# A change to a kernel

A Trainium2 kernel in Tile. Each change is traced through the code before it is run; then its result is given, and at the end why.

## The inputs

From the reference program:

~~~python
D_MODEL = 1024
BATCH = 1
SEQ = 1024
DEPTH = 1
EPS = 1e-6
A_HEAD_DIM = 64
A_HEADS_PER_GROUP = 4
A_GROUPS = ((128, 1), (512, 4), (2048, 16))
A_HEADS = A_HEADS_PER_GROUP * len(A_GROUPS)
A_WIDTH = A_HEADS * A_HEAD_DIM
A_OUT = A_HEADS_PER_GROUP * A_HEAD_DIM
A_ROT_DIM = A_HEAD_DIM // 4
A_ROPE_THETA = 500000.0
B_HEADS = 8
B_NOPE = 64
B_ROPE = 32
B_QK = B_NOPE + B_ROPE
B_V = 64
B_Q_RANK = 512
B_KV_RANK = 256
B_ROPE_THETA = 10000.0
B_BLOCK = 128
B_OUT = B_HEADS * B_V
D_FF = 4 * D_MODEL
IN_A = 3 * A_WIDTH
IN_B = B_Q_RANK + B_KV_RANK + B_ROPE
IN_G = 2 * D_MODEL
IN_TOTAL = IN_A + IN_B + IN_G
kernel_name = "hybrid_dilated_swa_mla_block"
_drawn_inputs = setup_inputs
def setup_inputs(seed: int = 0) -> dict:
    key = jax.random.key(seed)
    ks = jax.random.split(key, 18)
    f = jnp.float32
    def w(k, shape):
        return jax.random.normal(k, shape, f) * (shape[0] ** -0.5)
    def gain(k, n):
        return 1.0 + 0.05 * jax.random.normal(k, (n,), f)
    return {
        "x": jax.random.normal(ks[0], (BATCH, SEQ, D_MODEL), f),
        "norm_mix_pre": gain(ks[1], D_MODEL),
        "w_in": w(ks[2], (D_MODEL, IN_TOTAL)),
        "b_gate": 0.02 * jax.random.normal(ks[3], (IN_G,), f),
        "mla_q_norm": gain(ks[4], B_Q_RANK),
        "mla_w_uq": w(ks[5], (B_Q_RANK, B_HEADS * B_QK)),
        "mla_kv_norm": gain(ks[6], B_KV_RANK),
        "mla_w_ukv": w(ks[7], (B_KV_RANK, B_HEADS * (B_NOPE + B_V))),
        "w_o_a": w(ks[8], (A_OUT, D_MODEL)),
        "w_o_b": w(ks[9], (B_OUT, D_MODEL)),
        "w_out": w(ks[10], (D_MODEL, D_MODEL)),
        "norm_mix_post": gain(ks[11], D_MODEL),
        "norm_mlp_pre": gain(ks[12], D_MODEL),
        "w_ff1": w(ks[13], (D_MODEL, D_FF)),
        "w_ff2": w(ks[14], (D_FF, D_MODEL)),
        "norm_mlp_post": gain(ks[15], D_MODEL),
    }
def setup_inputs(seed=0):
    import zlib
    import numpy as np
    out = dict(_drawn_inputs(seed))
    spreads = {}
    factors = {'b_gate': 8.0}
    for name, (base, spread) in spreads.items():
        noise = np.random.default_rng([zlib.crc32(name.encode()), seed]).standard_normal(out[name].shape)
        drawn = base * np.exp(spread * noise) if base else spread * noise
        out[name] = __import__('jax').numpy.asarray(drawn.astype(out[name].dtype))
    for name, factor in factors.items():
        out[name] = (out[name] * factor).astype(out[name].dtype)
    return out
~~~

## The kernel

This version passes the check below. Parts that the changes do not touch are left out, as marked.

~~~python
from contextlib import ExitStack
from itertools import chain
import numpy as np
import concourse.bass as bass
import concourse.tile as tile
from concourse import mybir
from concourse.masks import make_identity
from concourse._compat import with_exitstack
F32 = mybir.dt.float32
F32R = mybir.dt.float32r
AF = mybir.ActivationFunctionType
ALU = mybir.AluOpType
AX = mybir.AxisListType
P = 128
S = 1024
D = 1024
KT = D // P
TT = S // P
# ... lines 19 to 24 left out
QR, KVR, ROPE = 512, 256, 32
BH, BQK, BV = 8, 96, 64
# ... lines 27 to 49 left out
def tile_hybrid_block(ctx: ExitStack, tc: tile.TileContext, a: dict):
    nc = tc.nc
    V, C, G, PE, SP = nc.vector, nc.scalar, nc.gpsimd, nc.tensor, nc.sync
    def pool(stack, name, side="left", **kw):
        return stack.enter_context(tc.tile_pool(name=name, bufs=1, side=side, reuse_waits="tile", **kw))
    def psum_pool(stack, name):
        return stack.enter_context(tc.tile_pool(name=name, bufs=1, space=bass.MemoryType.PSUM, reuse_waits="tile"))
    ctx.enter_context(tc.manual_schedule())
    const = pool(ctx, "const")
    dram = ctx.enter_context(tc.tile_pool(name="dram", bufs=1, space=bass.MemoryType.DRAM))
# ... lines 60 to 67 left out
    def bank(name, tag="n", bufs=None):
        return ps[0].tile([P, 512], F32, tag=tag, name=name, bufs=bufs or nbank[tag])
    def split(hi, lo, src, sub=None):
        C.copy(hi, src)
        (sub or V).tensor_sub(lo, src, f32(hi))
    def mm3(out, lhs, rhs, first, last):
        (lh, ll), (rh, rl) = lhs, rhs
        PE.matmul(out, lh, rh, start=first, stop=False)
        PE.matmul(out, lh, rl, start=False, stop=False)
        PE.matmul(out, ll, rh, start=False, stop=last)
    class Seven:
# ... lines 79 to 92 left out
        def times(self, out, u, name, b, first, last, cols=None):
            wh, wl = self.ops.pop((name, u)) if cols is None or cols[1] == 512 else self.ops[name, u]
            for k in range(4):
                c = slice(k * P, (k + 1) * P)
                bh, bl = self.b[b](k)
                if cols:
                    bh, bl = [x[:, slice(*cols)] for x in (bh, bl)]
                PE.matmul(out, wh[:, c], bh, start=first and k == 0, stop=False, skip_group_check=True)
                PE.matmul(out, wh[:, c], bl, start=False, stop=False, skip_group_check=True)
                PE.matmul(out, wl[:, c], bh, start=False, stop=k == 3, skip_group_check=True)
        def p1(self, u):
            z = bank("ps_z1", "n", self.n1)
            self.times(z, u, "a11", "b11", True, True)
            self.s1[u] = [z]
        def keep1(self, u):
            self.s1[u].append(self.work())
            C.copy(self.s1[u][1], self.s1[u][0])
        def p2(self, u):
            self.times(self.s1[u][0], u, "a12", "b21", False, True)
        def sums(self, u, new=None, eng=None):
            a11, _, a21, a22 = self.blocks(u)
# ... lines 114 to 121 left out
        def all_parts(self, u, x):
            if x:
                self.take(u, "a11", self.raw[u, 0][:, :512])
            s1, s2 = self.sums(u)
            yield
            self.sum_parts(u, s1, s2)
            yield
            if x:
                self.take(u, "a12", self.raw[u, 0][:, 512:])
            yield from self.late_parts(u, s2)
        def late_parts(self, u, s2, *eng):
# ... lines 133 to 136 left out
            yield
            self.take(u, "s3", s3, *eng)
            self.take(u, "s4", s4)
            yield
            self.take(u, "a22", a22)
            yield
        def unit(self, u, x, late=False):
# ... lines 144 to 147 left out
            zc, zb = bank("ps_zc", "b" if late else "c", self.nz), bank("ps_zb", "b", self.nz)
            if late:
                self.times(zc[:, :384], u, "s1", "t1", True, True, (0, 384))
# ... lines 151 to 153 left out
            yield
            if late:
                self.times(zc[:, 384:], u, "s1", "t1", False, True, (384, 512))
            else:
                self.times(zc, u, "s1", "t1", True, True)
# ... lines 159 to 163 left out
            yield
# ... lines 165 to 167 left out
            yield
            self.times(zc, u, "s4", "b22", False, True)
            V.tensor_add(u2, u2, zc)
            self.rest(u, 0, 1, u2)
            yield
# ... lines 173 to 175 left out
            yield
    HD = KT // 2
    gpre = const.tile([P, KT], F32, name="gpre")
    SP.dma_start(gpre, a["g_pre"])
    ident = const.tile([P, P], F32, name="ident")
    make_identity(nc, ident)
    mhalf = const.tile([P, TT], F32, name="mhalf")
    G.memset(mhalf, 0.5)
    C.activation(mhalf, mhalf, AF.Copy, scale=-1.0)
# ... lines 185 to 190 left out
    rq = const.tile([P, TT], F32, name="rq")
    r1 = const.tile([P, TT], F32, name="r1")
    r2 = const.tile([P, TT], F32, name="r2")
    kpe = const.tile([P, TT, ROPE], F32, name="kpe")
    def rsqrt(out, v):
        G.tensor_tensor(out, v, mhalf[:, :v.shape[1]], op=ALU.pow)
    vd = dram.tile([S, 6 * 192], F32, name="vd")
    rx = [dram.tile([192, S], F32, name=f"rx{i}") for i in range(2)]
    nx = dram.tile([1152, S], F32, name="nx")
    lat = [dram.tile([P, S], F32, name=f"lat{i}") for i in range(6)]
    st_oA, st_oB = ExitStack(), ExitStack()
    oA_pool = pool(st_oA, "oA", "right")
    oA = oA_pool.tile([P, 2, S], F32, name="oA")
    oA4 = [oA[:, i, c:c + 512] for i in range(2) for c in (0, 512)]
    st_x = ExitStack()
    X = {}
    def open_x(*names):
# ... lines 208 to 214 stand in the diff
    ptS = pool(st_p, "ptS")
    pwk = pool(st_p, "pwk")
    pop = pool(st_p, "pop")
    st_0 = ExitStack()
    p0 = pool(st_0, "p0", "right")
    xrow = [p0.tile([P, D], F32, name=f"xrow{t}") for t in range(TT)]
    rbc = p0.tile([P, 2, 512], F32, name="rbc")
    vos = oA.rearrange("p k t -> p (k t)")
    G.memset(vos[:, :1728], 1.0)
    def fetch_p(src):
        raw = praw.tile([P, 1024], F32, tag="raw", name="raw_p", bufs=4)[:, :src.shape[-1]]
        SP.dma_start(raw, src)
        return raw
    def op_p(src, sub=G):
        n = src.shape[-1]
        hi, lo = [pop.tile([P, 512], F32R, tag="op", name="op_p", bufs=17)[:, :n] for _ in range(2)]
        split(hi, lo, src, sub)
        return hi, lo
    def work_p():
        return oA4.pop() if last_unit else pwk.tile([P, 512], F32, tag="wk", name="wk", bufs=16)
    def tmp_p():
        return ptS.tile([P, 512], F32, tag="tS", name="tS_p", bufs=8)
    halves = [slice(0, 512), slice(512, S)]
# ... lines 238 to 243 left out
    def parts_v(i, m, eng=G):
        n = NV[i]
        raw = wv.pop((i, m))
        return [op_p(raw[:, c:c + n], e) for c, e in ((0, eng), (n, G))]
    row = lambda t: SP.dma_start(xrow[t], a["x"][t * P:(t + 1) * P, :])
    for k in range(KT):
        xraw.append([work_p() for _ in halves])
        for j, h in enumerate(halves):
            SP.dma_start(xraw[k][j], a["xT"][k * P:(k + 1) * P, h])
# ... lines 253 to 259 left out
    SP.dma_start(bgate, a["b_gate"])
    SP.dma_start(glat, a["g_lat"])
    ss = const.tile([P, TT], F32, name="ss")
    def square(t):
        if t % 2:
            C.activation(xrow[t], xrow[t], AF.Square, accum_out=ss[:, t:t + 1])
        else:
            V.tensor_tensor_reduce(out=xrow[t], in0=xrow[t], in1=xrow[t], scale=1.0, scalar=0.0,
                                   op0=ALU.mult, op1=ALU.add, accum_out=ss[:, t:t + 1])
    w1, w2 = [], []
    for k in range(KT):
        i, kk = divmod(k, HD)
        for j in range(2):
            hi, lo = X[QUARTER[i, j]]
            C.activation(hi[:, kk], xraw[k][j], AF.Copy, scale=gpre[:, k:k + 1])
# ... lines 275 to 284 left out
    def project(tiles, out, w, n):
        for k in range(KT):
            for t in tiles:
                hi, lo = X[QUARTER[k // HD, t // HD]]
                c = slice(t % HD * P, t % HD * P + P)
                mm3(out[t][:, :n], (hi[:, k % HD, c], lo[:, k % HD, c]), w[k], k == 0, k == KT - 1)
    def store_v(t, pp, i, scale):
        vo = vos[:, t % 3 * 576:t % 3 * 576 + 576]
        v4 = vo.rearrange("p (c u d) -> p c u d", c=3, u=3)
        C.activation(v4[:, :, 0:3:2, :], pp[:, :384].rearrange("p (c e d) -> p c e d", c=3, e=2), AF.Copy, scale=scale)
        SP.dma_start(vd[t * P:(t + 1) * P, i * 576:i * 576 + 576], vo)
    out1 = [bank("ps_v", tag, 2 if tag == "n" else 3) for tag in "nnbbbccc"]
# ... lines 297 to 303 left out
    for j in range(2):
        pr = bank("ps_r", "n", 2)
        for t in range(4):
            PE.transpose(pr[:, t * P:(t + 1) * P], r[:, 4 * j + t:4 * j + t + 1].to_broadcast([P, P]), ident)
        V.tensor_copy(rbc[:, j], pr)
    for t in range(2, TT):
        store_v(t, out1[t], 0, r[:, t:t + 1])
    out2 = {t: bank("ps_v", tag, 3) for t, tag in zip(range(4), "bbbc")}
    project(range(4), out2, w2, NV[1])
    for j in (1, 0):
# ... lines 314 to 316 left out
        for k in range(KT):
            hi, lo = X[QUARTER[k // HD, j]]
            split(hi[:, k % HD], lo[:, k % HD], xraw[k][j], G)
    st_0.close()
    open_x("t4", "t3", "t2")
    out2.update({t: bank("ps_v", tag, 2 if tag == "n" else 3) for t, tag in zip(range(4, TT), "nncc")})
    project(range(4, TT), out2, w2, NV[1])
    def store_2(t, scale):
        store_v(t, out2[t], 1, scale)
        C.activation(kpe[:, t, :], out2[t][:, 384:416], AF.Copy, scale=scale)
    NU = 17
    proj = Seven(lambda u, e: fetch_p(a["w_p"][2 * u + e]), {n: (lambda k, n=n: (X[n][0][:, k], X[n][1][:, k]))
                  for n in ("b11", "b21", "b22", "t1", "t2", "t3", "t4")},
# ... lines 330 to 333 left out
    for kk in range(HD):
        (b11, b12), (b21, b22) = [xraw[k] for k in (kk, kk + HD)]
        t1 = tmp_p()
# ... lines 337 to 361 left out
    done, leave = {}, []
    def put(u, e, j, z):
        tok = halves[j]
# ... lines 365 to 381 left out
        if u < 6:
            n = (2 * (u - 2) + e) * P
            SP.dma_start(nx[n:n + P, tok], z)
        elif u < 9:
            i = min(u - 6, 1)
            if u < 8 and e == j:
                C.activation(sums[i][j], z, AF.Square)
            else:
                s_ = work_p()
                C.activation(s_, z, AF.Square)
                G.tensor_add(sums[i][j], sums[i][j], s_)
            n = 2 * (u - 6) + e
            V.tensor_scalar(z, z, glat[:, n:n + 1], None, op0=ALU.mult)
            SP.dma_start(lat[n][:, tok], z)
        else:
            if last_unit:
                leave.append((zg[2 * (u - 9) + e][:, tok], z))
            else:
                SP.dma_start(zg[2 * (u - 9) + e][:, tok], z)
    def put_first(u, z):
        o = work_p()
        C.copy(o, z)
        put(u, 0, 0, o)
    proj.work, proj.first, proj.rest = work_p, put_first, put
    def mean_square(i, rank, out):
        pp = bank("ps_st", "c", 3)
        for t in range(TT):
            PE.matmul(pp[:, t:t + 1], sums[i][t // 4][:, t % 4 * P:t % 4 * P + P], ones, start=True, stop=True)
            yield
        V.tensor_scalar(out, pp[:, :TT], 1.0 / rank, EPS, op0=ALU.mult, op1=ALU.add)
# ... lines 412 to 415 left out
    for _ in proj.all_parts(0, False):
# ... lines 417 to 419 left out
    for u in range(NU):
# ... lines 421 to 425 left out
        for _ in proj.unit(u, u >= 2):
            next(more, None)
            for _ in range(2):
# ... lines 429 to 431 left out
        if u == 9:
            stats = chain(mean_square(0, KVR, rkv), mean_square(1, QR, rq))
# ... lines 434 to 440 left out
    pb = pool(stB, "pb", "right")
    stA = ExitStack()
    pqk = pool(stA, "pqk", "right")
    pa = pool(stA, "pa", "right")
    pmask = pool(stA, "pmask", "right")
    stR = ExitStack()
    pr_ = pool(stR, "pr", "right")
    st_w = ExitStack()
    pw = pool(st_w, "pw")
# ... lines 450 to 453 left out
    def fetch(src, rp=pw, bufs=4):
        raw = rp.tile([P, 1024], F32, tag="raw", name="raw", bufs=bufs)
        m = src.shape[-1]
        SP.dma_start(raw[:, :m], src)
        return raw[:, :m]
    def parts(raw, tag="W", size=768, bufs=8, sub=G):
        m = raw.shape[-1]
        hi = pw.tile([P, size], F32R, tag=tag, name=f"{tag}h", bufs=bufs)
        lo = pw.tile([P, size], F32R, tag=tag, name=f"{tag}l", bufs=bufs)
        split(hi[:, :m], lo[:, :m], raw, sub)
        return hi, lo
    def parts_g(raw, sub=G):
        return parts(raw, "wg", 1024, 4, sub)
# ... lines 467 to 475 left out
    def load_qk(j, g):
        for s_, (d, tag) in enumerate(((QT, "Q"), (KTt, "K"))):
            t_ = pqk.tile([HA + 1, S], F32, tag=tag, name=tag, bufs=5)
            d[j, g] = t_
            u = 6 * j + 3 * s_ + g
            for i in range(2):
                SP.dma_start(t_[8 * i:8 * i + 8], rx[i][8 * u:8 * u + 8])
            SP.dma_start(t_[16:HA], nx[48 * u:48 * u + 48])
        soon.append(lambda: G.memset(KTt[j, g][HA:HA + 1], -1.0))
    def load_v(g, pr):
        t_ = pa.tile([P, TT, 192], F32, tag="v", name="v", bufs=3)
        vt[g, pr] = t_
        c = (2 * g + pr) * 192
        src = vd[:, c:c + 192]
        if g == 0:
            SP.dma_start(t_, src.rearrange("(b p) c -> p b c", p=P))
        elif g == 1:
            src = src.rearrange("(h p d) c -> p d h c", h=2, d=4)
            for d in range(4):
                SP.dma_start(t_[:, 2 * d:2 * d + 2], src[:, d])
        else:
            SP.dma_start(t_, src.rearrange("(p b) c -> p b c", b=TT))
# ... lines 498 to 517 stand in the diff
        (V.tensor_copy if j or g else C.copy)(qh, QT[j, g][0:HA])
        C.copy(kh, KTt[j, g][0:HA])
        return qh, kh
    w_uq = [fetch(a["w_uq"][:, k * 768:k * 768 + 768]) for k in range(4)]
    fetch_q(0)
    madd, padd, p01 = [pmask.tile([P, n], F32, name=f"mask{i}") for i, n in enumerate((256, P, P))]
    ropes = p1.tile([P, S], F32, name="ropes")
    cb, sb = [ropes[:, c:c + 256].rearrange("p (t c) -> p t c", t=TT) for c in (0, 256)]
    r_ = [ropes[:, c:c + 128].rearrange("p (t c) -> p t c", c=32) for c in (512, 640, 768, 896)]
    spare = [r_[:2], r_[2:]]
    SP.dma_start(madd, a["band_add"])
    load_qk(0, 1)
    fetch_q(1)
    SP.dma_start(cb, a["cos_b"])
    SP.dma_start(sb, a["sin_b"])
    load_qk(0, 2)
    for t_, n in ((padd, "par_add"), (p01, "par_01")):
        SP.dma_start(t_, a[n])
    mgs = [pa.tile([P, 256], F32, name=f"mg{i}") for i in range(2)]
    for x in mgs:
        G.memset(x, 0.0)
    wuq = [parts(x) for x in w_uq[:2]]
    first = rounded(0, 0)
    wuq += [parts(x) for x in w_uq[2:]]
    qps = [parts_q(0)]
    while soon:
        soon.pop(0)()
    chores += [lambda: load_v(0, 0), lambda: load_qk(1, 0), lambda: load_v(1, 0), lambda: load_v(2, 0), lambda: load_qk(1, 1)]
    chores += [lambda x=x: SP.dma_start(*x) for x in leave]
# ... lines 547 to 556 left out
    def maxima(j, g, b0, qh, kh):
        n = 2 if g < 2 else 4
        pm = bank("ps_m").rearrange("p (b c) -> p b c", b=n)
        todo = []
        for b in range(b0, b0 + n):
# ... lines 562 to 567 left out
            PE.matmul(dst, tokens(qh, g, b), rhs, start=True, stop=True)
            todo.append((b, dst, mask, hi - lo))
        for b, dst, mask, m in todo:
            junk = pa.tile([P, 256], F32, tag="junk", name="junk", bufs=1)
            V.tensor_tensor_reduce(out=junk[:, :m], in0=dst, in1=mask, scale=1.0, scalar=-BIG,
                                   op0=ALU.add, op1=ALU.max, accum_out=mgs[(3 * j + g) % 2][:, 32 * b:32 * b + 1])
    def shift_a(j, g):
        row = QT[j, 0][HA:HA + 1]
        for hf in range(2):
            pm = bank("ps_mT")
            PE.transpose(pm[:, :P], mgs[(3 * j + g) % 2][:, hf * P:hf * P + P], ident)
            for b in range(4):
                src = pm[32 * b:32 * b + 1, :P]
                if g == 0:
                    C.copy(row[:, (hf * 4 + b) * P:(hf * 4 + b + 1) * P], src)
# ... lines 583 to 588 left out
    def rows(j, g):
        SP.dma_start(QT[j, g][HA:HA + 1], QT[j, 0][HA:HA + 1])
    def shifts(j):
        for g in range(3):
            for n, b in enumerate(range(0, TT, 2 if g < 2 else 4)):
                if n == 0:
                    now = near.pop()
# ... lines 596 to 600 left out
                yield 500 if j else 800
        yield 800
# ... lines 603 to 605 left out
        yield 2000
    def attend_a(j):
        pr, e = divmod(j, 2)
# ... lines 609 to 612 left out
        def pv(g, b, rhs, out, bk):
            PE.matmul(out, vt[g, pr][:, b, e * 64:e * 64 + P], rhs, start=bk not in seen, stop=False, skip_group_check=True)
            seen.add(bk)
        def keep_band(pt, f0, f1):
            for q in range(4):
                c0, c1 = max(f0, q * P), min(f1, (q + 1) * P)
                o, s_ = c0 - q * P, -1 if q % 2 else 1
                G.affine_select(out=pt[:, c0:c1], in_=pt[:, c0:c1], compare_op=ALU.is_ge, fill=0.0, base=s_ * o,
                                pattern=[[s_, c1 - c0]], channel_multiplier=-s_)
        def scores(g, b0):
            pq = bank("ps_sA")
            pt = pa.tile([P, 512], F32, tag="pA", name="pA", bufs=4)
            q, k = QT[j, g], KTt[j, g]
            if g < 2:
                n = TT if g == 0 else 2
                for b in (b0, b0 + 1):
                    lo, hi = band(b if g == 0 else b % 2, n)
                    o = (b % 2) * 256
                    PE.matmul(pq[:, o + lo:o + hi], tokens(k, g, b), other(q, g, b), start=True, stop=True)
                f0 = band(b0 if g == 0 else 0, n)[0]
                f1 = 256 + band(b0 + 1 if g == 0 else 1, n)[1]
                C.activation(pt[:, f0:f1], pq[:, f0:f1], AF.Exp, scale=A_SCALE)
                keep_band(pt, f0, f1)
                return pt
            for b in range(b0, b0 + 4):
                o = (b % 4) * P
                PE.matmul(pq[:, o:o + P], tokens(k, g, b), tokens(q, g, b), start=True, stop=True)
            C.activation(pt, pq, AF.Exp, scale=A_SCALE)
            pt4 = pt.rearrange("p (b c) -> p b c", b=4)
            V.scalar_tensor_tensor(pt4, pt4, BIG, p01.unsqueeze(1).to_broadcast([P, 4, P]), op0=ALU.min, op1=ALU.mult)
# ... lines 643 to 663 left out
        for g, b0 in [(g, b) for g in range(2) for b in range(0, TT, 2)] + [(2, 0), (2, 4)]:
            late.append((g, b0, scores(g, b0)))
            yield 350
            if len(late) > 2:
                values(*late.pop(0))
        for l in late:
            yield 420
            values(*l)
        mine, its = (slice(0, 64), slice(64, 128)) if e == 0 else (slice(64, 128), slice(0, 64))
        back = lambda x: x.rearrange("p (i k) -> p k i", k=2)
        po2 = po.rearrange("p (k i) -> p k i", k=2)
        C.copy(back(oA[mine, pr]), po2[mine])
        if e == 0:
            Lp[0] = pw.tile([P, 1024], F32, tag="raw", name="Lp", bufs=4)
        V.tensor_copy(back(Lp[0][mine]), po2[its])
        if e == 1:
            L = Lp[0]
            def norm(c):
                n = slice(c, c + P)
                V.reciprocal(L[:, n], L[:, n])
                G.tensor_mul(oA[:, pr, n], oA[:, pr, n], L[:, n])
            chores.extend(lambda c=c: norm(c) for c in range(0, S, P))
    Lp = [None]
    kvh = pkv.tile([P, 2, S], F32R, name="kvh")
    kvl = pkv.tile([P, 2, S], F32R, name="kvl")
    def rope_b(v, c, s, n):
        t1, t2 = spare[0]
        spare.reverse()
        G.tensor_mul(t1, v, c)
        G.tensor_mul(t2[:, :, 0:16], v[:, :, 16:32], s[:, :, 0:16])
        G.tensor_mul(t2[:, :, 16:32], v[:, :, 0:16], s[:, :, 16:32])
        G.tensor_add(v, t1, t2)
# ... lines 696 to 732 stand in the diff
        for hf in range(2):
            take = keys_b(0, hf)
# ... lines 735 to 746 stand in the diff
        yield 1300
        for b in range(NB):
            values_b(0, b, "n")
            yield 420
    ups = Filler(query_steps())
    def latents_kv():
        raws = [fetch(lat[i]) for i in range(2)]
        def times_r(j):
            pr = bank("ps_r")
            for t in range(4):
                PE.transpose(pr[:, t * P:(t + 1) * P], rkv[:, 4 * j + t:4 * j + t + 1].to_broadcast([P, P]), ident)
            for i in range(2):
                V.tensor_mul(raws[i][:, halves[j]], raws[i][:, halves[j]], pr)
        chores.extend(lambda j=j: times_r(j) for j in range(2))
        chores.extend(lambda i=i: split(kvh[:, i], kvl[:, i], raws[i], G) for i in range(2))
    NR = BQK + 1
    stK = ExitStack()
    KTh, KTl, QTh, QTl, mxp = [], [], [], [], []
    toks = halves
    wu = []
    def open_b():
        pk_ = pool(stK, "pk")
        mxp.append(pk_)
        for n, d, q in (("KTh", KTh, 2), ("KTl", KTl, 2), ("QTh", QTh, 1), ("QTl", QTl, 1)):
            d += [pk_.tile([NR, S], F32R, name=f"{n}{i}") for i in range(q)]
        for t_, x in [(KTh[0], -1.0), (KTh[1], -1.0), (KTl[0], 0.0), (KTl[1], 0.0), (QTl[0], 0.0)]:
            chores.append(lambda t_=t_, x=x: G.memset(f32(t_[96:97]), x))
    def third_b():
        pk_ = pool(stK, "pk3")
        for n, d in (("QTh", QTh), ("QTl", QTl)):
            d.append(pk_.tile([NR, S], F32R, name=f"{n}1"))
        G.memset(f32(QTl[1][96:97]), 0.0)
        for n, d, x in (("KTh", KTh, -1.0), ("KTl", KTl, 0.0)):
            d.append(pk_.tile([NR, S], F32R, name=f"{n}2"))
            G.memset(f32(d[2][96:97]), x)
    vB, vpool = {}, []
    def keys_b(pr, hf, tag="d"):
        tok = slice(hf * 512, hf * 512 + 512)
        pp = bank("ps_kB", tag)
        for k in range(2):
            o = slice(k * 512 + pr * P, k * 512 + pr * P + P)
            mm3(pp, (wu[0][0][:, o], wu[0][1][:, o]), (kvh[:, k, tok], kvl[:, k, tok]), k == 0, k == 1)
        def take(e):
# ... lines 790 to 802 stand in the diff
            mx[h] = mxp[0].tile([P, 2, TT], F32, tag="mx", name="mx", bufs=2)
        for hf in range(2):
            pq = bank("ps_mB", "d")
            PE.matmul(pq, QTh[h % 2][0:BQK, t * P:(t + 1) * P],
                      KTh[h % 3][0:BQK, hf * 512:hf * 512 + 512], start=True, stop=True)
            V.reduce_max(mx[h][:, hf, t:t + 1], pq, axis=AX.X)
        if t % 4 == 3:
            c = slice(t - 3, t + 1)
            V.tensor_max(mx[h][:, 0, c], mx[h][:, 0, c], mx[h][:, 1, c])
    def shift_b(h, hf):
        pq = bank("ps_mBT", "d")
        PE.transpose(pq[0:4, 0:P], mx[h][:, 0, hf * 4:hf * 4 + 4], ident)
        mT = ropes[0:4, hf * P:hf * P + P]
        C.copy(mT, pq[0:4, 0:P])
        row = ropes[96:97, toks[hf]]
        SP.dma_start(row.rearrange("o (b p) -> o b p", b=4), mT)
        return lambda: C.copy(QTh[h % 2][96:97, toks[hf]], row)
    def kpe_b(hf):
        pq = bank("ps_kpe", "d")
        for t in range(4):
            PE.transpose(pq[0:ROPE, t * P:t * P + P], kpe[:, 4 * hf + t, :], ident)
        split(KTh[0][64:96, toks[hf]], KTl[0][64:96, toks[hf]], pq[0:ROPE])
        for x in (KTh, KTl):
            V.tensor_copy(x[1][64:96, toks[hf]], f32(x[0][64:96, toks[hf]]))
    def first_b():
        yield 0
        yield 0
        for t in range(TT):
            max_b(0, t)
            yield 0
        yield 0
        put = [shift_b(0, hf) for hf in range(2)]
        yield 0
        for x in put:
            x()
        yield 0
    def values_b(bt, b, tag="d"):
        pp = bank("ps_vB", tag)
        for k in range(2):
            o = slice(k * 512 + bt * 256, k * 512 + bt * 256 + 256)
            tok = slice(b * P, (b + 1) * P)
            mm3(pp[:, :256], (kvh[:, k, tok], kvl[:, k, tok]), (wu[1][0][:, o], wu[1][1][:, o]), k == 0, k == 1)
        for u in range(2):
            i, bufs = (0, 2 * NB) if (b < NB if bt == 0 else u == 1 and 0 < b <= NB) else (1, 24 - 2 * NB)
            vtile = vpool[i].tile([P, 2, 192], F32R, tag="vB", name=f"vB_{bt}_{b}_{u}", bufs=bufs)
# ... lines 848 to 851 left out
            src = pp[:, u * 128:u * 128 + 128].rearrange("p (e d) -> p e d", e=2)
            split(dst[:, 0], dst[:, 1], src)
    open_b()
    near = [first]
    for ns in shifts(0):
        ups.run(ns)
        if soon:
            soon.pop(0)()
        elif chores:
            chores.pop(0)()
    for j in range(NJ):
# ... lines 863 to 869 left out
        for i, ns in enumerate(attend_a(j)):
# ... lines 871 to 881 left out
            if soon:
                soon.pop(0)()
            elif chores and (j < 2 or i % 2 and 2 * j - 4 < i < 10):
                chores.pop(0)()
# ... lines 886 to 898 left out
    oB = oB_pool.tile([P, 4, S], F32, name="oB")
# ... lines 900 to 902 left out
    def scores_b(h, b, hf, on_act, sub=G):
        ks, qs = slice(b * P, (b + 1) * P), slice(hf * 512, hf * 512 + 512)
        pq = bank("ps_sB", "s", 2)
        mm3(pq, (KTh[h % 3][:, ks], KTl[h % 3][:, ks]), (QTh[h % 2][:, qs], QTl[h % 2][:, qs]), True, True)
# ... lines 907 to 909 left out
        C.activation(pf, pq, AF.Exp, scale=B_SCALE)
        if on_act:
            C.copy(ph, pf)
# ... lines 913 to 916 left out
    def end_b(h, hf, po):
        c = slice(hf * 512, hf * 512 + 512)
        mine, its = (slice(0, 64), slice(64, 128)) if h % 2 == 0 else (slice(64, 128), slice(0, 64))
        if h % 2 == 0 and hf == 0:
            LpB[h // 2] = pw.tile([P, 1024], F32, tag="raw", name="LpB", bufs=4)
        C.copy(oB[mine, h // 2, c], po[mine])
        V.tensor_copy(LpB[h // 2][mine, c], po[its])
    def norm_b(pr, c, n=P, rows=slice(0, P)):
        c = slice(c * n, c * n + n)
        V.reciprocal(LpB[pr][rows, c], LpB[pr][rows, c])
        if rows.stop == P:
            V.tensor_mul(oB[:, pr, c], oB[:, pr, c], LpB[pr][:, c])
    LpB, pos, take = {}, {}, {}
    late, rows_b = [], []
    def values_times(h, b, hf, ph, pl):
        if b == 0:
            pos[h, hf] = bank("ps_oB", "o", 2)
        o = slice((h % 2) * 64, (h % 2) * 64 + P)
        vtile = vB[h // 2, b]
        mm3(pos[h, hf], (vtile[:, 0, o], vtile[:, 1, o]), (ph, pl), b == 0, b == TT - 1)
# ... lines 937 to 940 left out
    def parts_out(i, src, hi, lo):
        oh[i], ol[i] = hi, lo
        split(hi, lo, src)
    def halves_out(i, src):
        for hf in range(2):
            hi, lo = [pw.tile([P, 768], F32R, tag="W", name="ohw", bufs=8)[:, :512] for _ in range(2)]
            parts_out((i, hf), src[:, hf * 512:hf * 512 + 512], hi, lo)
    def wg_out(i, steps):
        wg = [pw.tile([P, 1024], F32R, tag="wg", name="ohg", bufs=4) for _ in range(2)]
        steps.append(lambda: parts_out(2 + i, oB[:, i], *wg))
    LAST = (11, 13, 14, 15)
    for h in range(BH):
        odd = h % 2
        side = [[] for _ in range(2 * TT)]
        first = 5 if odd else 3
        if h + 1 < BH:
            for hf in range(2):
                if odd:
                    side[2 * hf].append(lambda hf=hf: take.__setitem__(hf, keys_b((h + 1) // 2, hf)))
# ... lines 960 to 965 stand in the diff
            for t in range(TT):
                side[first + t].append(lambda t=t: max_b(h + 1, t))
        else:
            wg_out(1, side[6])
            side[8].append(lambda: halves_out(4, oB[:, 2]))
            side[0].append(lambda: w_o.append(fetch(a["w_o"][0])))
            side[3].append(lambda: w_o.append(parts(w_o.pop())))
            side[4].append(lambda: w_o.append(fetch(a["w_o"][1])))
            side[13].append(lambda: w_o.append(parts(w_o.pop())))
            for c in range(TT):
                side[3 + c + c // 3].append(lambda c=c: norm_b(3, c, rows=slice(0, 64)))
        if h == 5:
            wg_out(0, side[5])
        if h == 6:
            for i in range(2):
                side[2 * i].append(lambda i=i: parts_out(i, oA[:, i], kvh[:, i], kvl[:, i]))
        if h == 0:
            for i, d in enumerate((KTh, KTl)):
                side[7 + 4 * i].append(lambda d=d: C.copy(d[2][64:96], f32(d[0][64:96])))
            for b in range(NB, TT):
                side[b - NB].append(lambda b=b: values_b(0, b))
            for c in range(TT):
                side[TT + c].append(lambda: chores.pop(0)())
        if h == 2:
            for b in range(TT):
                side[2 * b + 1].append(lambda b=b: values_b(1, b))
        if h > 1:
            if not odd:
                for c in range(5):
                    side[11 + c].append(lambda c=c: norm_b(h // 2 - 1, c))
            else:
                for c in range(5, TT):
                    side[(c - 4 if h == 7 else c + 8)].append(lambda c=c: norm_b((h - 2) // 2, c))
        for i in range(2 * TT):
            b, hf = divmod(i, 2)
            on_act = first <= i < first + TT if h + 1 < BH else i % 2
            late.append((h, b, hf) + scores_b(h, b, hf, on_act, V if h == BH - 1 and i in LAST else G))
            for f in side[i]:
                f()
            if len(late) > 3:
                values_times(*late.pop(0))
    for l in late:
        values_times(*l)
    for c in range(4):
        n = slice(c * 256, c * 256 + 256)
# ... lines 1011 to 1020 left out
    last_h = pg.tile([P, S], F32R, name="last_h")
    last_l = pg.tile([P, S], F32R, name="last_l")
    oh[5], ol[5] = last_h, last_l
    def signal(f, hf):
        tok = slice(hf * 512, hf * 512 + 512)
        sg = []
        for i in range(2):
            s_ = pg.tile([P, 512], F32, tag="sg", name="sg", bufs=12)
            SP.dma_start(s_, zg[2 * f + i][:, tok])
            sg.append(s_)
        return sg
    def sigmoids(f):
        for hf in range(2):
            for i, s_ in enumerate(sgs[f, hf]):
                C.activation(s_, s_, AF.Sigmoid, bias=bgate[:, i * KT + f:i * KT + f + 1])
    def parts_w(raw):
        hi, lo = [pg.tile([P, 768], F32R, tag="wo", name="wog", bufs=4) for _ in range(2)]
        split(hi, lo, raw, G)
# ... lines 1039 to 1041 left out
    for c in range(4):
        n = slice(c * 256, c * 256 + 256)
        split(last_h[:, n], last_l[:, n], oB[:, 3, n], G)
# ... lines 1045 to 1049 left out
    acth = act_pool.tile([P, KT, S], F32R, name="acth")
    actl = act_pool.tile([P, KT, S], F32R, name="actl")
    st_wo = ExitStack()
    pwo = pool(st_wo, "pwo", "right")
    def parts_o(raw, p, bufs, sub=G):
        hi = p.tile([P, 1024], F32R, tag="wo", name="woh", bufs=bufs)
        lo = p.tile([P, 1024], F32R, tag="wo", name="wol", bufs=bufs)
        split(hi, lo, raw, sub)
        return [(hi[:, :512], lo[:, :512]), (hi[:, 512:], lo[:, 512:])]
    def product(pp, f, hf, ks, w, first, last):
        tok = slice(hf * 512, hf * 512 + 512)
        for k in ks:
            c = slice(k * P, (k + 1) * P)
            o = (oh[k, hf], ol[k, hf]) if k == 4 else (oh[k][:, tok], ol[k][:, tok])
            mm3(pp, (w[0][:, c], w[1][:, c]), o, k == first, k == last)
    def mix(f, hf, pa_, pb_):
        tok = slice(hf * 512, hf * 512 + 512)
        sg = sgs.pop((f, hf))
        for i, pp in enumerate((pa_, pb_)):
            V.tensor_mul(sg[i], pp, sg[i])
        V.tensor_add(sg[0], sg[0], sg[1])
        C.copy(acth[:, f, tok], sg[0])
        G.tensor_sub(actl[:, f, tok], sg[0], f32(acth[:, f, tok]))
    wo = []
    pend = []
    def finish(f, w, pp):
        for hf in range(2):
            product(pp[hf][1], f, hf, range(5, 6), w, 2, 5)
            mix(f, hf, *pp[hf])
    raw_o = {f: fetch(a["w_o"][f]) for f in (2,)}
    for f in range(KT):
# ... lines 1081 to 1087 left out
        pp = [[bank("ps_o", "n", 8) for _ in range(2)] for _ in range(2)]
        for hf in range(2):
            product(pp[hf][0], f, hf, range(2), w_o[f], 0, 1)
        for hf in range(2):
# ... lines 1092 to 1115 left out
    def fetch_f(src, p=None, tag="raw", bufs=4):
        raw = (p or pq_).tile([P, 1024], F32, tag=tag, name="raw_f", bufs=bufs)
        SP.dma_start(raw, src)
        return raw
    def op_parts(src, sub=G):
# ... lines 1121 to 1136 left out
    def out_mm(nh, t, w):
        tok = slice(t * P, (t + 1) * P)
        pp = bank("ps_mix", "n", 4)
# ... lines 1140 to 1150 left out
        o = po_.tile([P, 512], F32, tag="o2", name="o2", bufs=1)
# ... lines 1152 to 1155 left out
        C.activation(junk(), xts[t], AF.Square, accum_out=sq[:, 2, s1])
# ... lines 1157 to 1164 left out
    def keep(t, src, i0=0):
        todo = [(slice(i * HD, i * HD + HD), slice(t * P, (t + 1) * P), src[i]) for i in range(i0, 2)]
        for k, tok, x in todo:
# ... lines 1168 to 1172 left out
    for t in range(TT):
        pp = out_mm(0, t, wo)
# ... lines 1175 to 1178 left out
        C.activation(pp, pp, AF.Square, accum_out=sq[:, 0, t:t + 1])
# ... lines 1180 to 1191 left out
    def half(i, j):
        tok = slice(j * 512, j * 512 + 512)
# ... lines 1194 to 1196 left out
        V.scalar_tensor_tensor(o, z, 0.0, z, op0=ALU.max, op1=ALU.mult)
# ... lines 1198 to 1220 left out
    def spread(t, src, t3, r11, r21, low):
        b = t - HD
        tk, tok = slice(b * P, (b + 1) * P), slice(t * P, (t + 1) * P)
        p22 = src[1]
        t1, t2 = [sq4(tmp()) for _ in range(2)]
# ... lines 1226 to 1318 left out
        (b11, b12), (b21, b22) = [(r_[:, :512], r_[:, 512:]) for r_ in (rw[c, 2 * p], rw[c, 2 * p + 1])]
# ... lines 1320 to 1325 left out
        (s1, s2), (t1, t2) = ts[c, p], tt[c, p]
# ... lines 1327 to 1351 left out
        src = [parts_2(c, n, p) for p in range(len(CHUNKS[c]))]
# ... lines 1353 to 1374 left out
        for i, _ in enumerate(ff1.unit(f, x, f == 0)):
# ... lines 1376 to 1394 left out
    def product_2(c, n, b, py, first=True):
        for p in range(len(CHUNKS[c])):
            (lh, ll), (rh, rl) = ops2[c, n, p]
            col = slice(b * P, (b + 1) * P)
            out = py[:, (b % 2) * 512:(b % 2) * 512 + 512]
            for l, r_, e in ((lh, rh, 0), (lh, rl, 1), (ll, rh, 2)):
                PE.matmul(out, l[:, col], r_, start=first and p == 0 and e == 0, stop=p == len(CHUNKS[c]) - 1 and e == 2,
# ... lines 1402 to 1404 left out
    def end_sum(t, y, h=None):
        j = p2_.tile([P, D], F32, tag="junk", name="j2")
        c = slice(0, D) if h is None else slice(h * 512, h * 512 + 512)
        C.activation(j[:, c], y[:, c], AF.Square, accum_out=sf[:, h or 0, t:t + 1])
    def end_scale(t):
        s1 = slice(t, t + 1)
# ... lines 1411 to 1414 left out
    def end_gain(t, *engs):
        yg[t] = p2_.tile([P, D], F32, tag="rw", name="yg", bufs=4)
        for eng, c in zip(engs, halves if len(engs) > 1 else [whole]):
            eng.tensor_mul(yg[t][:, c], ys[t][:, c], gain[:, c])
    def end_store(t, c):
        y = ys[t][:, c]
        V.scalar_tensor_tensor(y, yg[t][:, c], sf[:, 2, t:t + 1], hres[t][:, c], op0=ALU.mult, op1=ALU.add)
        SP.dma_start(a["out"][t * P:(t + 1) * P, c], y)
# ... lines 1423 to 1425 left out
    def parts_u(c, j):
        n = slice(j * 512, j * 512 + 512)
        uo[j] = [op_parts(ru[c, i][:, n], V) for i in range(2)]
    def parts_w2(c):
        for i in range(2):
            for nh in range(2):
                x = rw[c, i][:, nh * 512:nh * 512 + 512]
                hi, lo = [p2_.tile([P, 512], F32R, tag="opw", name="oph", bufs=NOW) for _ in range(2)]
                split(hi, lo, x, G)
                wo2[i, nh] = hi, lo
    for i, (c, n) in enumerate(steps2):
# ... lines 1437 to 1440 left out
        for j in range(2):
# ... lines 1442 to 1450 left out
            else:
                C.copy(acc, py2)
# ... lines 1453 to 1455 left out
        if last:
# ... lines 1457 to 1472 left out
            if n in (7, 4):
                for t in range(4) if n == 7 else range(4, TT):
                    hres[t] = fetch_f(hd[t], *((pq_, "x" if t < 2 else "raw") if t < 4 else (p2_, "ru")))
    whole, halves = slice(0, D), [slice(0, 512), slice(512, D)]
    ys = [R23[:, b] for b in range(HD)] + [R47[:, b] for b in range(HD)]
    for t in range(TT):
        col = slice(t % HD * P, t % HD * P + P)
        py = wide("ps_y", bufs=4)
        for nh in range(2):
            ns = slice(nh * 512, nh * 512 + 512)
            for i in range(2):
                uh, ul = uo[t // HD][i]
                mm3(py[:, ns], (uh[:, col], ul[:, col]), wo2[i, nh], i == 0, i == 1)
# ... lines 1486 to 1489 left out
        else:
            end_store(t - 2, whole)
            for nh in range(2):
                V.tensor_add(ys[t][:, halves[nh]], ys[t][:, halves[nh]], py[:, halves[nh]])
                end_sum(t, ys[t], nh)
            end_gain(t, G, V)
        if 1 < t < TT - 1:
            end_store(t - 2, whole)
        end_scale(t)
    for t in (TT - 2, TT - 1):
        for n in halves:
            end_store(t, n)
    for st in (st_2, st_w2, st_s, st_q, st_ps):
        st.close()
def _tables():
    pos = np.arange(S, dtype=np.float32)
    def cs(theta, rot):
        half = rot // 2
        inv = np.float32(theta) ** (-(np.arange(half, dtype=np.float32) * np.float32(2.0) / np.float32(rot)))
        ang = (pos[:, None] * inv.astype(np.float32)[None, :]).astype(np.float64)
        c, s = np.cos(ang).astype(np.float32), np.sin(ang).astype(np.float32)
# ... lines 1511 to 1517 stand in the diff
    band = (c - p >= 0) & (c - p <= 128)
# ... lines 1519 to 1525 stand in the diff
    }
def _kmajor(w, n):
    k, m = w.shape
    return np.ascontiguousarray(w.reshape(k // P, P, m // n, n).transpose(2, 1, 0, 3).reshape(m // n, P, (k // P) * n))
def _layout(i):
    x = i["x"][0]
    w_in = i["w_in"]
    col = lambda v: np.ascontiguousarray(v.reshape(-1, P).T)
    o = 2304
    cols = np.arange(w_in.shape[1])
    base = [s * 768 + (g * 4 + j) * HA for j in range(NJ) for s in range(2) for g in range(3)]
    x1, x2, rest = [np.concatenate([cols[b + c:b + e] for b in base]) for c, e in ((0, 8), (8, 16), (16, HA))]
    units = []
    for c in range(2):
        for n, xs in enumerate((x1, x2)):
            m = 1024 + (2 * c + n) * 32
            units += [xs[96 * c:96 * c + 96], rest[m:m + 32]]
    units.append(rest[:1024])
# ... lines 1544 to 1549 stand in the diff
    out = {
        "x": x, "xT": x.T, "g_pre": col(i["norm_mix_pre"]), "b_gate": col(i["b_gate"]),
        "w_v1": _kmajor(w_in[:, 1536:1920], 384)[0],
# ... lines 1553 to 1559 stand in the diff
        "g_post": i["norm_mix_post"], "g_mlp": i["norm_mlp_pre"], "g_last": i["norm_mlp_post"],
        "w_ff1": _kmajor(i["w_ff1"], P), "w_ff2": i["w_ff2"],
    }
    out.update(_tables())
    return {k: np.ascontiguousarray(v) for k, v in out.items()}
def kernel(**inputs):
    import concourse.bacc as _bacc
    from concourse.bass_utils import run_bass_kernel_spmd as _run
    nc = _bacc.Bacc("TRN2", target_bir_lowering=False, num_devices=1, dynamic_dma_scratch_size=1024)
    arrays, aps = {}, {}
    for name, v in _layout({k: np.asarray(v) for k, v in inputs.items()}).items():
        arrays[f"in_{name}"] = v
        aps[name] = nc.dram_tensor(f"in_{name}", v.shape, mybir.dt.from_np(v.dtype), kind="ExternalInput").ap()
    aps["out"] = nc.dram_tensor("out_0", (S, D), F32, kind="ExternalOutput").ap()
    with tile.TileContext(nc) as tc:
        tile_hybrid_block(tc, aps)
    res = _run(nc, [arrays], core_ids=[0])
    return res.results[0]["out_0"].reshape(1, S, D)
~~~

## The check

Each version is built for the chip and then run in the instruction-level simulator with its race detector on. The run must end, and the outputs must be finite and agree with the reference within bounds. A version can fail by a data race, a semaphore race, a deadlock, NaN or inf, wrong values, a read of memory that it has not written, or a refusal by the build. The simulator fills memory that was never written with NaN and refuses most reads of bytes that still belong to an earlier tile. Tile gives a tile its slot at its first write; tiles of one tag take their slots in the order in which the code first writes them, while other ready work may be reordered; a deadlock over slots is found when the kernel is built.

## Change 1, to the kernel above

~~~diff
--- before.py
+++ after.py
@@ -208,7 +208,7 @@
         for n in names:
             px_ = pool(st_x, f"x_{n}", "right")
             X[n] = [px_.tile([P, HD, 512], F32R, name=f"x_{n}{c}") for c in "hl"]
-    open_x("b22", "b21", "t1", "b11")
+    open_x("b11", "t1", "b21", "b22")
     QUARTER = {(0, 0): "b11", (0, 1): "t1", (1, 0): "b21", (1, 1): "b22"}
     st_p = ExitStack()
     praw = pool(st_p, "praw")
@@ -498,20 +498,27 @@
     chores, soon = [], []
     load_qk(0, 0)
     q_raw = {}
-    Qtok = pb.tile([P, TT, BH * BQK], F32, name="Qtok")
+    qd = [dram.tile([P, S], F32, name=f"qd{i}") for i in range(6)]
+    def stage():
+        return pb.tile([P, S], F32, tag="q", name="stage", bufs=2)
     def fetch_q(i):
-        if i < 2:
-            q_raw[i] = [pa.tile([P, 512], F32, tag="pA", name="q_raw", bufs=4) for _ in range(2)]
-        else:
-            o = (3072, 4608)[i - 2]
-            q_raw[i] = [Qtok.rearrange("p t c -> p (t c)")[:, o + c:o + c + 512] for c in (0, 512)]
+        raw = stage().rearrange("p (k t) -> p k t", k=4)
+        c = slice(i * 256, (i + 1) * 256)
         for k in range(4):
-            SP.dma_start(q_raw[i][k // 2][:, k % 2 * 256:k % 2 * 256 + 256], lat[2 + k][:, i * 256:(i + 1) * 256])
+            SP.dma_start(raw[:, k], lat[2 + k][:, c])
+        table = pa.tile([P, 2, 256], F32, tag="rt", name="rot_b", bufs=2)
+        SP.dma_start(table, a["rot_b"][:, :, c])
+        q_raw[i] = raw, table
     def parts_q(i):
-        qp = [pw.tile([P, 1024], F32R, tag="wg", name="qp", bufs=4) for _ in range(2)]
-        for c, src in zip(halves, q_raw.pop(i)):
-            split(qp[0][:, c], qp[1][:, c], src, G if i else V)
-        return [x.rearrange("p (k t) -> p k t", k=4) for x in qp]
+        pr = bank("ps_r")
+        for t in range(2):
+            PE.transpose(pr[:, t * P:(t + 1) * P], rq[:, 2 * i + t:2 * i + t + 1].to_broadcast([P, P]), ident)
+        raw, table = q_raw.pop(i)
+        qp = [pw.tile([P, 1024], F32R, tag="wg", name="qp", bufs=4).rearrange("p (k t) -> p k t", k=4) for _ in range(2)]
+        for c in (slice(0, 2), slice(2, 4)):
+            V.tensor_mul(raw[:, c], raw[:, c], pr[:, :256].unsqueeze(1).to_broadcast([P, 2, 256]))
+            split(qp[0][:, c], qp[1][:, c], raw[:, c], G if i else V)
+        return qp[0], qp[1], table
     def rounded(j, g):
         qh = pr_.tile([HA, S], F32R, tag="qh", name="qh", bufs=2)
         kh = pr_.tile([HA, S], F32R, tag="kh", name="kh", bufs=2)
@@ -696,37 +703,48 @@
     NB = 5
     ready = []
     def query_steps():
-        bc = lambda x, t: x[:, t, :].unsqueeze(1).to_broadcast([P, 4, 32])
-        def four(t, c):
-            qh, ql = qps[t // 2]
-            o = t % 2 * P
-            pp = bank("ps_uq", "d", 2)
-            for k in range(4):
-                w = [x[:, c * 384:c * 384 + 384] for x in wuq[k]]
-                mm3(pp[:, :384], (qh[:, k, o:o + P], ql[:, k, o:o + P]), w, k == 0, k == 3)
-                if k < 3:
-                    yield 480
-            q = Qtok[:, t, c * 384:(c + 1) * 384]
-            C.activation(q, pp[:, :384], AF.Copy, scale=rq[:, t:t + 1])
-            rope_b(q.rearrange("p (h d) -> p h d", d=BQK)[:, :, 64:96], bc(cb, t), bc(sb, t), 4)
-            yield 480
+        done = []
+        def two(i, n):
+            qh, ql, table = qps[i]
+            pp = bank("ps_uq", "d", 2).rearrange("p (f t) -> p f t", f=2)
+            for e in range(2):
+                c = slice((2 * n + e) * P, (2 * n + e + 1) * P)
+                for k in range(4):
+                    mm3(pp[:, e], [x[:, c] for x in wuq[k]], (qh[:, k], ql[:, k]), k == 0, k == 3)
+                    if k == 1:
+                        while done:
+                            done.pop(0)()
+                    if e == 0 or k < 3:
+                        yield 320
+            o = pa.tile([P, 2, 256], F32, tag="qs", name="qs", bufs=4)
+            if n:
+                C.copy(o, pp)
+            else:
+                o2 = pa.tile([P, 2, 256], F32, tag="qs", name="qs", bufs=4)
+                for x, y in ((o, 0), (o2, 1)):
+                    V.tensor_mul(x, pp, table[:, y].unsqueeze(1).to_broadcast([P, 2, 256]))
+                G.tensor_sub(o[:, 0], o[:, 0], o2[:, 1])
+                G.tensor_add(o[:, 1], o[:, 1], o2[:, 0])
+            for e in range(2):
+                done.append(lambda e=e: SP.dma_start(qd[2 * n + e][:, i * 256:(i + 1) * 256], o[:, e]))
+            yield 320
         def rope_k(n):
             rope_b(kpe[:, 4 * n:4 * n + 4], cb[:, 4 * n:4 * n + 4], sb[:, 4 * n:4 * n + 4], 4)
-        for t in range(TT):
-            i = t // 2
-            if t % 2 == 0 and i < 3:
+        for i in range(4):
+            if i < 3:
                 qps.append(parts_q(i + 1))
-            if t % 2 == 0 and i < 2:
+            if i < 2:
                 fetch_q(i + 2)
-            if t in (4, 5):
-                rope_k(t - 4)
-            if t == 5:
+                rope_k(i)
+            if i == 2:
                 wu.append(fetch(a["w_uk"]))
-            if t == 6:
+            if i == 3:
                 wu.append(fetch(a["w_uv"]))
-                wu[0] = parts_g(wu[0])
-            for c in range(2 if t < 6 else 1):
-                yield from four(t, c)
+            for n in range(3 if i < 2 else 2):
+                yield from two(i, n)
+        yield from two(2, 2)
+        wu[0] = parts_g(wu[0])
+        load_q(0)
         for hf in range(2):
             kpe_b(hf)
             yield 430
@@ -735,12 +753,12 @@
             take(0)
             yield 1280
             take(1)
-        yield from four(6, 1)
-        queries_b(0, 0)
-        yield 430
-        yield from four(7, 1)
-        queries_b(0, 1)
-        yield 430
+        for hf in range(2):
+            queries_b(0, hf)
+        yield from two(3, 2)
+        while done:
+            done.pop(0)()
+        load_q(1)
         ready.append(True)
         yield 840
         wu[1] = parts_g(wu[1])
@@ -790,13 +808,17 @@
             i = (2 * pr + e) % 3
             split(KTh[i][0:64, tok], KTl[i][0:64, tok], pp[e * 64:e * 64 + 64])
         return take
+    qst = {}
+    def load_q(h):
+        qst[h] = stage()
+        p0_ = h % 2 * 64
+        SP.dma_start(qst[h][0:64], qd[2 + h // 2][p0_:p0_ + 64])
+        for i in range(2):
+            SP.dma_start(qst[h][64 + 16 * i:80 + 16 * i], qd[i][16 * h:16 * h + 16])
     def queries_b(h, hf):
         e = h % 2
         tok = slice(hf * 512, hf * 512 + 512)
-        pq = bank("ps_qB", "d")
-        for t in range(4):
-            PE.transpose(pq[0:BQK, t * P:(t + 1) * P], Qtok[:, hf * 4 + t, h * BQK:(h + 1) * BQK], ident)
-        split(QTh[e][0:BQK, tok], QTl[e][0:BQK, tok], pq[0:BQK])
+        split(QTh[e][0:BQK, tok], QTl[e][0:BQK, tok], qst[h][0:BQK, tok])
     mx = {}
     def max_b(h, t):
         if t == 0:
@@ -960,6 +982,8 @@
                     for e in range(2):
                         side[2 * hf + e].append(lambda hf=hf, e=e: take[hf](e))
                 side[3 * odd + hf].append(lambda hf=hf: queries_b(h + 1, hf))
+            if h + 2 < BH:
+                side[8].append(lambda: load_q(h + 2))
                 i = first + 5 + 3 * hf
                 side[i].append(lambda hf=hf: rows_b.append(shift_b(h + 1, hf)))
                 side[min(i + 3, 15)].append(lambda: rows_b.pop(0)())
@@ -1511,7 +1535,8 @@
         lay = lambda x: np.ascontiguousarray(x.reshape(TT, P, rot).transpose(1, 0, 2))
         return c, s, lay(np.concatenate([c, c], 1)), lay(np.concatenate([-s, s], 1))
     ca, sa = cs(500000.0, 16)[:2]
-    _, _, cb, sb = cs(10000.0, ROPE)
+    c_, s_, cb, sb = cs(10000.0, ROPE)
+    rot_b = np.stack([np.tile(x.T, (BH, 1)) for x in (c_, s_)], 1)
     rot = np.stack([np.tile(x.T, (P // 8, 1)) for x in (ca, sa)])
     rot[0, 96:], rot[1, 96:] = 1, 0
     p, c = np.arange(P)[:, None], np.arange(256)[None, :]
@@ -1519,7 +1544,7 @@
     par = (np.arange(P)[:, None] - np.arange(P)[None, :]) % 2 == 0
     f = np.float32
     return {
-        "rot_a": rot, "cos_b": cb, "sin_b": sb,
+        "rot_a": rot, "rot_b": rot_b, "cos_b": cb, "sin_b": sb,
         "band_add": np.where(band, f(0), f(NEG)).astype(f),
         "par_add": np.where(par, f(0), f(NEG)).astype(f),
         "par_01": par.astype(f),
@@ -1544,6 +1569,8 @@
     units += [cols[o + QR:o + QR + KVR], cols[o:o + QR]]
     for f in range(KT):
         units += [cols[3104 + c * D + f * P:][:P] for c in range(2)]
+    q_cols = np.arange(BH * BQK).reshape(BH, BQK)
+    q_cols = np.concatenate([q_cols[:, c].ravel() for c in (slice(64, 80), slice(80, 96), slice(0, 64))])
     ukv = i["mla_w_ukv"].reshape(KVR, BH, 128)
     w_o = np.concatenate([_kmajor(i["w_o_a"], P), _kmajor(i["w_o_b"], P)], 2)
     wout = i["w_out"].reshape(KT // 2, 2, P, 2, 512).transpose(3, 0, 2, 1, 4).reshape(2, KT // 2, P, 1024)
@@ -1553,7 +1580,7 @@
         "w_v2": _kmajor(np.concatenate([w_in[:, 1920:2304], w_in[:, o + QR + KVR:3104]], 1), 416)[0],
         "w_p": _kmajor(w_in[:, np.concatenate(units)], P),
         "g_lat": col(np.concatenate([i["mla_kv_norm"], i["mla_q_norm"]])),
-        "w_uq": _kmajor(i["mla_w_uq"], 768)[0],
+        "w_uq": _kmajor(i["mla_w_uq"][:, q_cols], 768)[0],
         "w_uk": _kmajor(ukv[:, :, :64].reshape(KVR, 512), 512)[0],
         "w_uv": _kmajor(ukv[:, :, 64:].reshape(KVR, 512), 512)[0],
         "w_o": w_o, "w_out": wout,
~~~

### Trace

1. The hunks in order.
- `open_x`: the four pools of `X` open in reverse order on the right side; the names are unchanged.
- `Qtok` goes. New are the DRAM tiles `qd` (6 × [128, 1024]), `stage()` (tag "q", 2 slots in `pb`) and `table` (tag "rt", 2 slots in `pa`). `parts_q` gains a `ps_r` bank with two transposes of `rq` and a `V.tensor_mul`.
- `query_steps`: `four` becomes `two(i, n)`, with tag "qs" (4 slots) and deferred stores to `qd`. `parts_g(wu[0])` moves and `load_q` is added.
- Tail of `query_steps`: `queries_b(0, hf)`, `two(3, 2)`, flush of `done`, `load_q(1)`.
- `load_q` and `qst` are new; `queries_b` splits from SBUF and loses its PSUM bank.
- Head loop: `if h + 2 < BH:` with `load_q(h + 2)` is inserted at `side[8]`.
- Host side: `rot_b`, and the `q_cols` permutation of `w_uq`.

2. Does `open_x` break a lookup? `X[n]` is keyed by name and `QUARTER` is unchanged. All four pools close together with `st_x`, so only the addresses differ.

3. Layout of `q_cols`. It holds 128 columns of rope first halves (16h+r), 128 of second halves and 512 of nope (64h+d).
- `two` uses the column block `2*n+e`. So n=0 gives `qd[0]`, `qd[1]`; n=1 gives `qd[2]`, `qd[3]` (heads 0 to 3); n=2 gives `qd[4]`, `qd[5]` (heads 4 to 7).
- `load_q(h)` reads `qd[2 + h // 2][p0_:p0_ + 64]` and rows 16h of `qd[0]` and `qd[1]` into rows 64:80 and 80:96. For h=5 that is `qd[4][64:128]` and rows 80:96, which is head 5.
- `rot_b` is [128, 2, 1024], with row p holding frequency p % 16.
- The rope gives `o[:,0] = x1·c − x2·s` and `o[:,1] = x2·c + x1·s`. That matches `rope_b` with its table `[-s, s]`.

4. Operands.
- `V.tensor_mul(raw, raw, pr...)` and `V.tensor_mul(x, pp, table...)` each take one PSUM input. The GpSimd ops touch only `o` and `o2` in SBUF.
- The transposes put `rq` of tokens (2i+t)·128 into columns t·128, which lines up with the token slice `i*256`.
- `pp[:, 0]` and `pp[:, 1]` share a bank. Group e=0 ends before the `start` of e=1. The Trainium skill, "PSUM — Partial Sum Buffer", states that a first matmul clears bits and leaves data. Nothing accumulates into e=0 afterwards, so its result survives.

5. Tag "q", 2 slots, in write order: `fetch_q(0)`, `fetch_q(1)`, `fetch_q(2)`, `fetch_q(3)`, `load_q(0)`, `load_q(1)`.
- `fetch_q(2)` needs raw 0, which `parts_q(0)` has already read. `fetch_q(3)` needs raw 1, read by `parts_q(1)` at i=0.
- `load_q(0)` needs raw 2 (read at i=1), and `load_q(1)` needs raw 3 (read at i=2). Each release precedes its reuse.

6. Tag "rt", 2 slots. At i=0, `fetch_q(2)` writes table 2, which needs the slot of table 0.
- Table 0 is read by `two(0, 0)`, which comes later in the code than this DMA.
- On SP the blocked DMA stands ahead of later loads. The question is whether `two(0, 0)` needs one of them. Its inputs `wuq`, `qps[0]` and table 0 are all loaded earlier, so the matmul inputs do not.
- Its VectorE multiplies queue behind attention work interleaved by `ups.run`. That work could need an SP load issued after the blocked DMA, such as `rows` or a chore.
- The `Filler` pacing is left out, so this cannot be decided. A deadlock here is possible and not shown.

7. Tag "wg", 4 slots, two per `qp`. `parts_q(2)` at i=1 takes the slots of `qps[0]`, finished at i=0. `parts_q(3)` takes those of `qps[1]`. `parts_g(wu[0])` follows `two(2, 2)`, the last reader of `qps[2]`. `parts_g(wu[1])` follows `two(3, 2)`. No wait points forward.

8. Does `load_q(0)` read `qd` columns that are not yet stored?
- It needs all 1024 columns of `qd[0]`, `qd[1]` and `qd[2]`; the last of them come from `two(3, 0)` and `two(3, 1)`.
- Stores are deferred in `done` and flushed at `k == 1` of the next `two`. `two(3, 1)` flushes those of (3, 0), and `two(2, 2)` flushes those of (3, 1). Both precede `load_q(0)`.
- The stores of (2, 2) go out in `two(3, 2)`, and the rest in the final `while done`. `qd[4]` and `qd[5]` are first read by `load_q(4)`. Every read has an earlier writer.
- The lambdas close over the `i`, `n` and `o` of their own call.
- For "qs", the tiles are o, o2, o, o per i. A slot is reused only after its tile's last use, any store from it included.

9. The head-loop hunk, by indentation. `for hf in range(2):` stands at 12 spaces, and its body at 16.
- The inserted `if h + 2 < BH:` stands at 12 spaces and ends that loop.
- The three old lines at 16 spaces, `i = first + 5 + 3 * hf`, the `shift_b(h + 1, hf)` append and the `rows_b.pop(0)()` append, now belong to the `if`. They run once, with the leftover `hf = 1`.
- h=0: first=3 and i=11, so only `shift_b(1, 1)` is queued, with its copy at `side[14]`. h=3: first=5 and i=13, so only `shift_b(4, 1)`, with its copy at 15. h=6: the condition is false, so head 7 gets no shift at all.
- Appends and pops of `rows_b` stay paired, so tracing raises no error.

10. Who writes row 96 of `QTh`?
- The printed writer is `C.copy(QTh[h % 2][96:97, toks[hf]], row)` in `shift_b`.
- `open_b` sets row 96 of `KTh`, `KTl` and `QTl[0]`. `third_b` runs `G.memset(f32(QTl[1][96:97]), 0.0)` and sets `KTh[2]`, `KTl[2]`. Neither touches `QTh`.
- `queries_b` writes rows `0:BQK`, that is 0 to 95.
- `first_b` calls `shift_b(0, hf)` for both halves, which fills row 96 of `QTh[0]` only.
- `QTh[1][96, 0:512]` therefore has no writer once `shift_b(1, 0)` is gone.

11. Who reads it? `scores_b(1, 0, 0, ...)` passes `QTh[h % 2][:, qs]`, all 97 rows with `qs` = 0:512, to `mm3`. That is the first step of head 1, and it reads 512 unwritten fp32 values on partition 96.
- If those bytes belonged to an earlier tile, the read is refused. The pool `pk3` opens late, after other pools have been used.
- If they were never used, the read is one of memory that it has not written, which fails the check too.
- Where `third_b` is called, and what lay at that address before, is left out.
- Heads 2, 4 and 6 would also use the stale shift of head 0 in the first half. A shift cancels in the normalisation, and these heads come later.

12. `load_q(h + 2)` at `side[8]` takes the slot of `qst[h]`, whose readers ran during head h−1. `queries_b(h + 2, hf)` reads it during head h+1. That order holds. Space shrinks by 24 KiB for `Qtok` and grows by 8 + 4 + 8 KiB, in `pb` and `pa`.

13. Weighing. The unwritten row of step 10 is read on every schedule, at the first score matmul of head 1. The slot wait of step 6 is only a possible deadlock that rests on unseen pacing, and it would be met earlier, at the build. Layout, rope and store order close. The forecast is a failure by reading unwritten or earlier-owned bytes of `QTh[1]`.

Verdict before the run: it reads memory that it has not written, or goes out of bounds (chance of passing: 3 in 100).

### Result

The version read memory that it had not written, or went out of bounds.

~~~text
RuntimeError: Attempt to read data for sbuf tensor QTh1_5413 (id: 810) accessed memory that's potentially conflicting with
  - x_t3h_750 (line 210, id: 95)
  - x_t2l_756 (line 210, id: 98)
~~~

## Trying a fix

Steps 9 to 11 found this fault. `QTh1_5413` (id 810) is `QTh[1]`, with half of row 96 unwritten; `x_t3h_750` (id 95) and `x_t2l_756` (id 98), made at line 210, owned those bytes. The three shift lines must return to the `hf` loop, ahead of the `if`.

~~~diff
--- before.py
+++ after.py
@@ -983,9 +983,9 @@
                         side[2 * hf + e].append(lambda hf=hf, e=e: take[hf](e))
                 side[3 * odd + hf].append(lambda hf=hf: queries_b(h + 1, hf))
-            if h + 2 < BH:
-                side[8].append(lambda: load_q(h + 2))
                 i = first + 5 + 3 * hf
                 side[i].append(lambda hf=hf: rows_b.append(shift_b(h + 1, hf)))
                 side[min(i + 3, 15)].append(lambda: rows_b.pop(0)())
+            if h + 2 < BH:
+                side[8].append(lambda: load_q(h + 2))
             for t in range(TT):
                 side[first + t].append(lambda t=t: max_b(h + 1, t))
~~~

Both halves of row 96 get a shift for every head from 1 to 7, before that head's scores. `load_q(h + 2)` stays at `side[8]`, after the readers of the slot it takes. No tile or space is added. The remaining risk is a fault hidden by the early stop: wrong values from the new query layout, or a race in later heads. The layout and store order closed in the trace, so a pass is likely. Chance of passing: 91 in 100.

The patched version passed the check.

The run confirms the cause: with the three shift lines back in the loop, the whole check passes, though the patched version was not run on a chip. The patch cures the fault, adds no order and gives up nothing of the change. Only "must return to the `hf` loop, ahead of the `if`" is too strong: `load_q` could also be queued before the loop, since only the three lines' place in the loop matters.

## Why change 1 failed

The deciding rule comes from the check: the simulator refuses most reads of bytes that still belong to an earlier tile, and this matmul operand's read is one of them. Before the change, the loop over `hf` queued both `shift_b(h + 1, hf)` calls for each next head, so both halves of row 96 had a writer. On a chip the matmul would take stale operand bytes as the softmax shift in place of the row maximum; how far outputs would move is not run.

The trace in hindsight. The forecast of the trace was right, and steps 9 to 11 decided it. Two remarks in step 8 are false. The first, "the tiles are o, o2, o, o per i", holds for i=0 and i=1 only. For i=2 and i=3 the loop runs n=0 and n=1, which gives o, o2, o each, and `two(2, 2)` and `two(3, 2)` add one tile each at the end. Every slot is still reused only after its tile's last use. The second is that `qd[4]` and `qd[5]` are first read by `load_q(4)`: that call reads `qd[4]` alone among the two, and `qd[5]` is first read by `load_q(6)`. Both reads come after the final `while done`, so the conclusion of step 8 stands. In step 4, "The GpSimd ops touch only `o` and `o2`" leaves out the `split` of `parts_q`, whose subtraction runs on `G` for i above 0; its operands `raw` and `qp` lie in SBUF too, so no GpSimd operand is in PSUM there. In step 12, the readers of `qst[0]` run in `query_steps`, before the head loop, so its order holds for h=0 too.

The remark in step 11 on heads 2, 4 and 6 is true of the code; heads 3, 5 and 7 would read the unwritten first half of row 96 of `QTh[1]`, as head 1 does. Step 11 left the earlier owner of the bytes open, resting on left-out lines; the message settles it. Step 6's slot deadlock on tag "rt" rested on unseen pacing; the patched version keeps those lines and passed, so it did not occur.

To carry over. When a line is inserted into the middle of a Python loop body that queues kernel work, check the indentation of the lines after it, rerun the loop by hand, and list which bytes of a tile lose a writer.
